# A change to a kernel

A Trainium2 kernel in Tile. Each change is traced through the code before it is run; then its result is given, and at the end why.

## The inputs

From the reference program:

~~~python
D_MODEL = 1024
BATCH = 1
SEQ = 512
DEPTH = 1
HEAD_DIM = 64
MIX_WIDTH = D_MODEL
N_HEADS_A = (MIX_WIDTH // 2) // HEAD_DIM
N_HEADS_B = (MIX_WIDTH // 2) // HEAD_DIM
D_NOPE = HEAD_DIM
D_ROPE = HEAD_DIM // 2
KV_RANK = 2 * HEAD_DIM
V_DIM = HEAD_DIM
IDX_HEADS = 8
IDX_DIM = HEAD_DIM
TOPK_MAX = 256
Q_BLOCK = 128
DILATED_PATTERNS = ((128, 1), (512, 4), (2048, 16))
CROSS_HEADS = 4
CROSS_HEAD_DIM = D_MODEL // CROSS_HEADS
MEM_TOKENS = 256
D_FF = 4 * D_MODEL
ROPE_THETA = 10000.0
NORM_EPS = 1e-6
IN_SIZES = (N_HEADS_A * D_NOPE,
            N_HEADS_A * D_ROPE,
            KV_RANK,
            D_ROPE,
            IDX_HEADS * IDX_DIM,
            IDX_DIM,
            IDX_HEADS,
            3 * N_HEADS_B * HEAD_DIM)
IN_COLS = 512 + 256 + 128 + 32 + 512 + 64 + 8 + 1536 if D_MODEL == 1024 else int(np.sum(IN_SIZES))
DEPTH_2 = 2
GRID_W = 64
CTX_LEN = 256
MIX_WIDTH_2 = D_MODEL
S5_WIDTH = (3 * MIX_WIDTH_2) // 4
S5_H = 16
S5_P = 64
CONV_K = 3
def setup_inputs(seed=0):
    out = dict(first_inputs(seed))
    for name, value in second_inputs(seed + 1).items():
        if name != "x":
            out[name + "_2"] = value
    return out
def setup_inputs(seed=0):
    import zlib
    import numpy as np
    out = dict(_drawn_inputs(seed))
    spreads = {}
    factors = {'norm_mix_g': 3.369,
     'kv_norm_g': 8.0,
     'norm_cross_g': 8.0,
     'norm_mem_g': 8.0,
     'norm_mlp_g': 3.66,
     'norm_final_g': 3.396,
     'ctx_2': 64.0,
     'c_ctx_2': 64.0,
     'norm_g_2': 8.0,
     'ada_b_2': 3.788,
     's5_lam_re_2': 64.0,
     's5_lam_im_2': 38.976,
     's5_log_step_2': 55.712,
     's5_b_re_2': 48.64,
     's5_b_im_2': 45.264,
     's5_c_re_2': 51.76,
     's5_c_im_2': 54.728,
     's5_d_2': 7.582,
     's5_glu_w_2': 2.945,
     's5_glu_b_2': 42.579,
     'pool_scale_2': 40.98,
     'final_g_2': 7.983}
    for name, (base, spread) in spreads.items():
        noise = np.random.default_rng([zlib.crc32(name.encode()), seed]).standard_normal(out[name].shape)
        drawn = base * np.exp(spread * noise) if base else spread * noise
        out[name] = __import__('jax').numpy.asarray(drawn.astype(out[name].dtype))
    for name, factor in factors.items():
        out[name] = (out[name] * factor).astype(out[name].dtype)
    return out
~~~

## The kernel

This version passes the check below. Parts that the changes do not touch are left out, as marked.

~~~python
import math
from itertools import chain
import numpy as np
import concourse.bass as bass
import concourse.tile as tile
from concourse import bacc, mybir
from concourse._compat import with_exitstack
from concourse.bass_utils import run_bass_kernel_spmd
from concourse.masks import make_identity
F32 = mybir.dt.float32
F32R = mybir.dt.float32r
AF = mybir.ActivationFunctionType
OP = mybir.AluOpType
AX = mybir.AxisListType
PSUM = bass.MemoryType.PSUM
S = 512
D = 1024
NB = S // 128
NEG = -1e30
TAKEN = -3e38
def shape_constants():
    f = np.float32
    c = {}
    def rope_tables(d):
        inv = np.power(f(10000.0), -np.arange(0, d, 2, dtype=f) / f(d)).astype(f)
        ang = (np.arange(S, dtype=f)[:, None] * inv[None, :]).astype(f)
        cos, sin = np.cos(ang), np.sin(ang)
        return np.concatenate([cos, cos], 1), np.concatenate([-sin, sin], 1)
    c64, s64 = rope_tables(64)
    c32, s32 = rope_tables(32)
    c["k_rope"] = np.ascontiguousarray(np.concatenate([c64, s64, c32, s32], 1).astype(f))
    p = np.arange(128)[:, None]
    j = np.arange(512)[None, :]
    rel = p + 384 - j
    mult = ((rel >= 0) & (rel <= 128)).astype(np.int64)
    mult += (rel >= 0) & (rel % 4 == 0)
    mult += (rel >= 0) & (rel % 16 == 0)
    with np.errstate(divide="ignore"):
        dm = np.where(mult > 0, 8.0 * np.log(np.maximum(mult, 1)), NEG)
    cm = np.where(rel >= 0, 0.0, NEG)
    c["k_masks"] = np.ascontiguousarray(np.concatenate([dm, cm], 1).astype(f))
    rr, cc = np.divmod(np.arange(S), 64)
    omega = np.power(f(10000.0), -np.arange(256, dtype=f) / f(256)).astype(f)
    ra = (rr.astype(f)[:, None] * omega).astype(f)
    ca = (cc.astype(f)[:, None] * omega).astype(f)
    c["k_pos"] = np.concatenate([np.sin(ra), np.cos(ra), np.sin(ca), np.cos(ca)], 1).astype(f)
    t = np.arange(S).reshape(64, 8).T.ravel()
    w = 2 * np.pi * (np.outer(t, np.arange(S // 2).reshape(32, 8).T.ravel()) % S) / S
    half = np.stack([np.cos(np.pi * t), 0 * t], 1)
    c["k_dft"] = np.concatenate([np.cos(w), half, np.sin(w)], 1).astype(f)
    j = np.arange(64)
    w = 2 * np.pi * (np.outer(j, j) % 64) / 64
    norm = 1.0 / math.sqrt(S * 64)
    eye2 = np.eye(2)
    c["k_chan"] = np.concatenate([np.kron(eye2, np.cos(w)) * norm, -np.kron(eye2, np.sin(w)) * norm], 1).astype(f)
    pool = np.zeros((4, NB, 128, 144))
    for g, win in enumerate((2, 4, 8, 16)):
        m = np.zeros((S, S))
        for q in range(S):
            lo, hi = max(q - win // 2, 0), min(q + win // 2, S)
            m[lo:hi, q] = 1.0 / (hi - lo)
            m[q, q] -= 1.0
        wide = np.zeros((S, S + 16))
        wide[:, 8:-8] = m
        for i in range(NB):
            pool[g, i] = wide[i * 128:(i + 1) * 128, i * 128:i * 128 + 144]
    c["k_pool"] = np.ascontiguousarray(pool.transpose(2, 1, 0, 3).reshape(128, -1).astype(f))
    return c
class Net:
    def __init__(self, ctx, tc, A):
        self.ctx, self.tc, self.nc, self.A = ctx, tc, tc.nc, A
        self.n = 0
    def nm(self, s):
        self.n += 1
        return f"{s}_{self.n}"
    def setup(self):
        ctx, tc, nc, A = self.ctx, self.tc, self.nc, self.A
        P = lambda name, bufs, **k: ctx.enter_context(tc.tile_pool(name=name, bufs=bufs, **k))
        self.const = P("const", 1)
        self.sm = P("sm", 8)
        self.wp = P("wp", 2)
        self.t4 = P("t4", 12)
        self.big = P("big", 9)
        self.ps = P("ps", 1, space=PSUM)
        self.dram = P("dram", 1, space=bass.MemoryType.DRAM)
        self.ident = self.const.tile([128, 128], F32, name="ident")
        make_identity(nc, self.ident)
        self.mhalf = self.const.tile([128, 1], F32, name="mhalf")
        nc.vector.memset(self.mhalf, -0.5)
        self.sides = []
        self.late = []
    def t4k(self, name):
        return self.t4.tile([128, D], F32, tag="t4", name=self.nm(name))
    def b8(self, name, shape, dtype=F32, pool=None):
        return (pool or self.big).tile(list(shape), dtype, tag="b8", name=self.nm(name))
    def wload(self, src, nk, cols, tile=None, parts=1):
        nc = self.nc
        if not isinstance(cols[0], tuple):
            cols = [cols]
        n = sum(b - a for a, b in cols)
        raw = self.wp.tile([128, nk, n], F32, tag="raw", name=self.nm("raw"))
        tile = tile or (lambda what, *a: self.wp.tile(*a, tag=what, name=self.nm(what)))
        hi = tile("whi", [128, nk, n], F32R)
        lo = tile("wlo", [128, nk, n], F32R)
        for j in range(parts):
            u = slice(j * nk // parts, (j + 1) * nk // parts)
            o = 0
            for a, b in cols:
                nc.sync.dma_start(raw[:, u, o:o + b - a],
                                  src[u.start * 128:u.stop * 128, a:b].rearrange("(k p) n -> p k n", p=128))
                o += b - a
            m = max(1024 // n, 1)
            for k in range(u.start, u.stop, m):
                k = slice(k, min(k + m, u.stop))
                nc.scalar.activation(hi[:, k], raw[:, k], AF.Copy)
                nc.vector.tensor_sub(lo[:, k], raw[:, k], hi[:, k].bitcast(F32))
        return hi, lo
    def bank(self, tag, bufs):
        return self.ps.tile([128, 512], F32, tag=tag, bufs=bufs, name=self.nm(tag))
    def mm(self):
        return self.bank("mm", 3)
    def trp(self):
        return self.bank("tr", 2)
    def behind(self, n=200):
        return self.tc.high_priority(offset=-n)
    def step(self):
        for side in self.sides:
            next(side, None)
    def after(self, n, f):
        self.late.append((n, f))
    def flush(self, all=False):
        late, self.late = self.late, []
        for n, f in late:
            if n == 1 or all:
                f()
            else:
                self.late.append((n - 1, f))
    def mm3(self, out, ks, first=True, final=True):
        nc = self.nc
        n = len(ks)
        for i, ((lh, ll), (rh, rl)) in enumerate(ks):
            nc.tensor.matmul(out, lh, rh, start=(first and i == 0), stop=False)
            nc.tensor.matmul(out, lh, rl, start=False, stop=False)
            nc.tensor.matmul(out, ll, rh, start=False, stop=(final and i == n - 1))
    def gemm_tok(self, hT, W, cols, evac, blocks=range(NB), last=1, then=None, ready=(), hold=False):
        nk = len(hT)
        nums = list(range(len(cols)))
        groups = [[n] for n in nums[:len(cols) - last]] + [nums[len(cols) - last:]]
        for g in groups:
            ws = [ready[n] if n < len(ready) else self.wload(W, nk, cols[n]) for n in g]
            self.step()
            for i in blocks:
                for n, w in zip(g, ws):
                    c = cols[n]
                    self.tok(hT, w, i, c[0] if not isinstance(c[0], tuple) else c[0][0], evac)
                if then and g is groups[-1]:
                    then(i)
        if then and not hold:
            self.flush(True)
    def tok(self, hT, w, i, c, evac):
        wh, wl = w
        n = wh.shape[2]
        p = self.mm()[:, :n]
        t = slice(i * 128, i * 128 + 128)
        self.mm3(p, [((h[:, t], l[:, t]), (wh[:, k], wl[:, k])) for k, (h, l) in enumerate(hT)])
        self.flush()
        evac(i, c, n, p)
    def gemm_ch(self, hT, W, cols, evac, first=0, ready=()):
        nk = len(hT)
        nt = hT[0][0].shape[1]
        nums = list(range(len(cols)))
        groups = ([(nums[:first], 2)] if first else []) + [([n], 1) for n in nums[first:]]
        for g, parts in groups:
            ws = [ready[n] if n < len(ready) else self.wload(W, nk, cols[n]) for n in g]
            self.step()
            for q in range(parts):
                t = slice(q * nt // parts, (q + 1) * nt // parts)
                for n, (wh, wl) in zip(g, ws):
                    for m in range(wh.shape[2] // 128):
                        p = self.mm()[:, :nt // parts]
                        u = slice(m * 128, m * 128 + 128)
                        self.mm3(p, [((wh[:, k, u], wl[:, k, u]), (h[:, t], l[:, t])) for k, (h, l) in enumerate(hT)])
                        self.flush()
                        evac(cols[n][0] + m * 128, t, p)
    def gemm_wide(self, hT, W, cols, evac, blocks=range(NB), then=None, ready=(), hold=False):
        nk = len(hT)
        half = nk // 2
        ks = [range(half), range(half, nk)]
        loads = iter(ready)
        load = lambda c, q: next(loads, None) or self.wload(W[q * half * 128:(q + 1) * half * 128], half, c)
        def part(p, i, q, w):
            t = slice(i * 128, i * 128 + 128)
            self.mm3(p, [((hT[k][0][:, t], hT[k][1][:, t]), (w[0][:, k - ks[q][0]], w[1][:, k - ks[q][0]])) for k in ks[q]],
                     q == 0, q == 1)
            self.flush()
        for c in cols:
            n = c[1] - c[0]
            if then and c is cols[-1]:
                ws = [load(c, q) for q in range(2)]
                self.step()
                for i in blocks:
                    p = self.mm()[:, :n]
                    for q in range(2):
                        part(p, i, q, ws[q])
                    evac(i, c[0], n, p)
                    then(i)
                continue
            ps = {}
            for q in range(2):
                w = load(c, q)
                self.step()
                for i in blocks:
# ... lines 213 to 215 left out
                    if q == 1:
                        evac(i, c[0], n, ps[i])
        if then and not hold:
            self.flush(True)
    def row(self, ap, dst, queue=None):
        (queue or self.nc.gpsimd).dma_start(dst, bass.AP(tensor=ap.tensor, offset=ap.offset, ap=[[0, 128], [1, dst.shape[1]]]))
        return dst
    def rms(self, x, n, junk, eps=1e-6):
        nc = self.nc
        ss = self.sm.tile([128, 1], F32, tag="ss", name=self.nm("ss"))
        nc.scalar.activation(junk, x, AF.Square, scale=1.0 / math.sqrt(n), accum_out=ss)
        r = self.sm.tile([128, 1], F32, tag="rinv", name=self.nm("rinv"))
        nc.gpsimd.tensor_scalar(r, ss, eps, 1.0, op0=OP.add, op1=OP.mult)
        nc.gpsimd.tensor_tensor(r, r, self.mhalf, op=OP.pow)
        return r
    def new_T(self, what, nk=8, nt=S, pool=None):
        per = 2048 // nt
        g = [(self.b8(what + "h", (128, per, nt), F32R, pool), self.b8(what + "l", (128, per, nt), F32R, pool))
             for _ in range(nk // per)]
        return g, [(h[:, k], l[:, k]) for h, l in g for k in range(per)]
    def to_T(self, h, parts, i, perm=False):
        nc = self.nc
        t = slice(i * 128, i * 128 + 128)
        per = parts[0][0].shape[1]
        nk = per * len(parts)
        for k0 in range(0, nk, 4):
            p = self.trp().rearrange("p (k t) -> p k t", t=128)
            for k in range(4):
                nc.tensor.transpose(p[:, k], h[:, (k0 + k) * 128:(k0 + k + 1) * 128], self.ident)
            hi, lo = parts[k0 // per]
            k = k0 % per
            if perm:
                f = lambda a: a[:, k:k + 4].rearrange("p a (k c) -> p a c k", k=8)[:, :, i * 16:i * 16 + 16]
                self.split(p.rearrange("p a (c k) -> p a c k", k=8), f(hi), f(lo))
            else:
                self.split(p, hi[:, k:k + 4, t], lo[:, k:k + 4, t])
    def split(self, src, hi, lo):
        self.nc.scalar.activation(hi, src, AF.Copy)
        self.nc.vector.tensor_sub(lo, src, hi.bitcast(F32))
    def norm_T(self, x, g, hT, i, shift=None, perm=False, wait=0):
        nc = self.nc
        h = self.t4k("h")
        r = self.rms(x, D, h)
        nc.vector.scalar_tensor_tensor(h, x, r, g, op0=OP.mult, op1=OP.mult)
        if shift is not None:
            nc.vector.tensor_add(h, h, shift)
        self.after(wait + 1, lambda: self.to_T(h, hT, i, perm))
        if not wait:
            self.flush()
    def gain_row(self, ap):
        return self.row(ap, self.t4k("gain"))
    def rope(self, src, dst, cos, sin, nh, d):
        nc = self.nc
        hd = d // 2
        n = nh * d
        t = self.t4k("rope")
        a = t[:, :n].rearrange("p (h d) -> p h d", d=d)
        b = t[:, 512:512 + n].rearrange("p (h d) -> p h d", d=d)
        nc.vector.tensor_mul(a, src, cos[:, None, :].to_broadcast([128, nh, d]))
        nc.vector.tensor_mul(b[:, :, :hd], src[:, :, hd:], sin[:, None, :hd].to_broadcast([128, nh, hd]))
        nc.vector.tensor_mul(b[:, :, hd:], src[:, :, :hd], sin[:, None, hd:].to_broadcast([128, nh, hd]))
        nc.vector.tensor_add(dst, a, b)
    def load_x(self, i):
        t = self.t4k("x")
        self.nc.sync.dma_start(t, self.A["x"][0, i * 128:(i + 1) * 128, :])
        return t
    def tr(self, srcs, dst, vec=False):
        nc = self.nc
        p = self.trp().rearrange("p (k t) -> p k t", t=128)[:, :len(srcs)]
        m = srcs[0].shape[1]
        for k, s in enumerate(srcs):
            nc.tensor.transpose(p[:m, k], s, self.ident)
        if vec:
            nc.vector.tensor_copy(dst, p[:m])
        else:
            nc.scalar.activation(dst, p[:m], AF.Copy)
    def proj(self):
        nc, A = self.nc, self.A
        W = A["w_in"][0]
        R3 = lambda p, d: p.rearrange("p (h d) -> p h d", d=d)
        ts = [slice(i * 128, i * 128 + 128) for i in range(NB)]
        x = [self.load_x(i) for i in range(0, 1)]
        g = self.row(A["norm_mix_g"][0], self.t4k("gain"), nc.sync)
        x += [self.load_x(i) for i in range(1, 4)]
        hp, hT = self.new_T("hT")
        for i in range(NB):
            self.norm_T(x[i], g, hp, i)
        latent = [((768, 928), (1440, 1512))]
        ws = [self.wload(W, 8, latent[0], parts=4)]
        tab = self.t4k("tab")
        rt = tab[:, :NB * 192].rearrange("p (i n) -> p i n", i=NB)
# ... lines 307 to 325 left out
        self.wi = [None] + [self.sm.tile([128, 8], F32, name=f"wi{i}", bufs=1) for i in range(1, NB)]
        def sbuf(p, n):
            t = self.t4k("pe")
            nc.scalar.activation(t[:, :n], p, AF.Copy)
            return t[:, :n]
# ... lines 331 to 342 left out
            def late():
                pp = self.trp()
                nc.tensor.transpose(pp[:, :128], ckv, self.ident)
                nc.tensor.transpose(pp[:32, 128:256], kr, self.ident)
                nc.tensor.transpose(pp[:, 256:384], t[:, 256:384], self.ident)
                nc.scalar.activation(ckvT[:, ts[i]], pp[:, :128], AF.Copy)
                self.split(pp[:, 256:384], kih[:, ts[i]], kil[:, ts[i]])
                for k in self.kaT:
                    nc.vector.tensor_copy(k[64:96, :, ts[i]], pp[:32, None, 128:256].to_broadcast([32, 4, 128]))
# ... lines 352 to 359 left out
            def late():
                pp = self.trp()[:, :256].rearrange("p (k t) -> p k t", t=128)
                for k in range(2):
                    nc.tensor.transpose(pp[:, k], t[:, k * 128:(k + 1) * 128], self.ident)
                for b in range(2):
                    u, v = slice(64 * b, 64 * b + 64), slice(64 - 64 * b, 128 - 64 * b)
                    hi, lo = [qi[i][w, h + b:h + 4:2] for w in (u, v)]
                    self.split(pp[u], hi, lo)
            self.after(1, late)
        self.gemm_tok(hT, W, latent, e_lat, ready=ws)
        self.gemm_tok(hT, W, cols(928, 1440, 256), e_idx, blocks=range(1, NB))
# ... lines 371 to 381 left out
        def e_b(dst, base):
            def f(i, c, n, p):
                h0 = (c - base) // 64
                t = self.t4k("qkb")[:, :256]
                self.rope(R3(sbuf(p, n), 64), R3(t, 64), c64[i], s64[i], 4, 64)
                self.step()
                self.after(1, lambda: self.tr([t[:, :128], t[:, 128:]], dst[:, h0 // 2:h0 // 2 + 2, ts[i]], vec=bool(i % 2)))
            return f
        def e_v(i, c, n, p):
            c -= 2536
            nc.scalar.activation(self.vb[:, i, c:c + n], p, AF.Copy)
            self.step()
# ... lines 394 to 400 left out
        for _ in self.sides[0]:
# ... lines 402 to 415 left out
            def late():
                pp = self.trp().rearrange("p (k t) -> p k t", t=128)
                for k in range(2):
                    nc.tensor.transpose(pp[:, k], t[:, k * 128:(k + 1) * 128], self.ident)
                for k in range(2):
                    for q in range(4):
                        dst, src = self.qaT[k][64:96, q, ts[i]], pp[q * 32:q * 32 + 32, k]
                        if q % 2:
                            nc.vector.tensor_copy(dst, src)
                        else:
                            nc.scalar.activation(dst, src, AF.Copy)
            self.after(1, late)
        def e_qn(c, t, p):
            q, h = self.qaT[c // 256], c // 64 % 4
            nc.scalar.activation(q[:64, h], p[:64], AF.Copy)
            nc.vector.tensor_copy(q[:64, h + 1], p[64:])
# ... lines 432 to 436 left out
    def index(self, i, qi, acc):
# ... lines 438 to 450 left out
        for j in range(16):
            m8 = self.sm.tile([128, 8], F32, tag="m8", name=self.nm("m8"))
# ... lines 453 to 458 left out
    def soft(self, p, mask, scale, w):
        nc = self.nc
        t = self.t4k("soft")
        s, e = t[:, :w], t[:, 512:512 + w]
        st = self.sm.tile([128, 4], F32, tag="st", name=self.nm("st"))
        nc.vector.tensor_tensor_reduce(s, p, mask, scale=-scale, scalar=3e38, op0=OP.add, op1=OP.min,
                                       accum_out=st[:, 0:1])
        nc.scalar.activation(e, s, AF.Exp, bias=st[:, 0:1], scale=-1.0, accum_out=st[:, 1:2])
        nc.vector.reciprocal(st[:, 2:3], st[:, 1:2])
        nc.vector.tensor_scalar(e, e, st[:, 2:3], None, op0=OP.mult)
        return e
    def attend(self, i, kind):
# ... lines 471 to 488 left out
        def turn(es):
            pt = self.t4k("pt")
            for b, e in enumerate(es):
                pp = self.trp()
                for j in range(i + 1):
                    nc.tensor.transpose(pp[:, j * 128:(j + 1) * 128], e[:, j * 128:(j + 1) * 128], self.ident)
                dst = pt[:, b * 512:b * 512 + w]
                if b:
                    nc.vector.tensor_copy(dst, pp[:, :w])
                else:
                    nc.scalar.activation(dst, pp[:, :w], AF.Copy)
            return pt
        def values(hp, pt):
            if hp == 0:
                o.append(self.bank("pv", 1).rearrange("p (h t) -> p h t", t=128))
            v = self.va if kind else self.vb
            for j in range(i + 1):
                for b in range(2):
                    h = 2 * hp + b
                    nc.tensor.matmul(o[0][64 * b:64 * b + 64, hp], v[:, j, h * 64:h * 64 + 64],
                                     pt[:, b * 512 + j * 128:b * 512 + j * 128 + 128], start=(j == 0), stop=(j == i))
            if hp == 3:
                hi, lo = (self.oa if kind else self.ob)[0][0]
                self.split(o[0], hi[:, :, ts], lo[:, :, ts])
        for hp in range(4):
# ... lines 514 to 516 left out
            def late(hp=hp, es=es):
                pt = turn(es)
                self.after(1, lambda: values(hp, pt))
            self.after(1, late)
    def add_to_x(self, i, c, n, p):
        self.nc.vector.tensor_add(self.x[i][:, c:c + n], p, self.x[i][:, c:c + n])
    def mem_norm(self):
        nc, A = self.nc, self.A
        g = self.gain_row(A["norm_mem_g"][0])
        mp, self.mT = self.new_T("mT", nt=256)
        for i in range(2):
            x = self.t4k("mem")
            nc.sync.dma_start(x, A["mem"][0, i * 128:(i + 1) * 128, :])
            self.norm_T(x, g, mp, i, wait=3 + i)
    def mem_path(self):
        nc, A = self.nc, self.A
        self.kcT = [self.b8("kcT", (128, 8, 256), F32R, self.big2) for _ in range(2)]
        self.vc = self.b8("vc", (128, 2, 1024), pool=self.big2)
        W = A["w_kv_cross"][0]
        self.gemm_ch(self.mT, W, cols(0, D, 256), lambda c, t, p: self.split(p, *[k[:, c // 128] for k in self.kcT]))
        self.gemm_wide(self.mT, W, cols(D, 2 * D, 512),
                       lambda i, c, n, p: nc.scalar.activation(self.vc[:, i, c - D:c - D + n], p, AF.Copy),
                       blocks=range(2))
    def cross(self):
        nc, A = self.nc, self.A
        g = self.gain_row(A["norm_cross_g"][0])
        hp, hT = self.new_T("hc")
        self.gemm_tok(self.oa[1], A["w_out"][0][:512], cols(0, D, 512), self.add_to_x, last=2,
                      then=lambda i: self.norm_T(self.x[i], g, hp, i, wait=2))
        self.mem_path()
        qp, qT = self.new_T("qc")
        def e_q(c, t, p):
            hi, lo = qp[c // 512]
            k = c // 128 % 4
            self.split(p, hi[:, k], lo[:, k])
# ... lines 552 to 557 left out
        def weights(i, h):
            ts = slice(i * 128, i * 128 + 128)
            p = self.bank("sc", 2)[:, :256]
            self.mm3(p, [([t[:, ts] for t in qT[2 * h + k]], [t[:, 2 * h + k] for t in self.kcT]) for k in range(2)])
            return self.soft(p, zero, 1.0 / 16, 256)
        def turn(e):
            pp = self.trp()
            for j in range(2):
                nc.tensor.transpose(pp[:, j * 128:(j + 1) * 128], e[:, j * 128:(j + 1) * 128], self.ident)
            pt = self.t4k("pt")[:, :256]
            nc.scalar.activation(pt, pp[:, :256], AF.Copy)
            return pt
        def values(i, h, pt):
            ts = slice(i * 128, i * 128 + 128)
            if h % 2 == 0:
                o[0] = self.bank("pv", 1).rearrange("p (k t) -> p k t", t=128)
            for k in range(2):
                for j in range(2):
                    c = h * 256 + k * 128
                    nc.tensor.matmul(o[0][:, 2 * (h % 2) + k], self.vc[:, j, c:c + 128], pt[:, j * 128:(j + 1) * 128],
                                     start=(j == 0), stop=(j == 1))
            if h % 2:
                hi, lo = op[h // 2]
                self.split(o[0], hi[:, :, ts], lo[:, :, ts])
# ... lines 582 to 597 left out
        self.gemm_wide(oT, A["w_o_cross"][0], cols(0, D, 512), self.add_to_x,
                       then=lambda i: self.norm_T(self.x[i], g, hp, i, wait=2))
    def mlp(self):
        nc, A = self.nc, self.A
        hT = self.hm
# ... lines 603 to 612 left out
            def e_up(c, t, p):
                k = c // 128 % 4
                w = t.stop - t.start
                b = self.t4k("r")
                r, s = b[:, :w], b[:, 512:512 + w]
                nc.scalar.activation(r, p, AF.Relu)
                nc.scalar.activation(s, r, AF.Square)
                self.split(s, ap[0][:, k, t], ap[1][:, k, t])
# ... lines 621 to 623 left out
        for _ in self.sides.pop():
            pass
        return aT
    def first(self):
        A = self.A
        self.proj()
        self.x = [self.load_x(i) for i in range(NB)]
        self.vectors()
        self.sides = [self.ada()]
        self.mem_norm()
        self.gemm_tok(self.ob[1], A["w_out"][0][512:], cols(0, D, 512), self.add_to_x)
        self.cross()
    def ada(self):
        nc, A = self.nc, self.A
# ... lines 638 to 640 left out
        cond = self.const.tile([128, 2, 8], F32, name="cond")
        ones = self.const.tile([128, 32], F32, name="ones")
# ... lines 643 to 646 left out
        self.adaD = self.dram.tile([2, 6144], F32, name="adaD")
        for g in range(6):
# ... lines 649 to 652 left out
            bt, gt = bg[:, :512], bg[:, 512:]
            rows = lambda t, v: t[64 * v:64 * v + 64].rearrange("(q r) n -> q r n", r=32)[:, 0]
            for v in vs:
                nc.gpsimd.dma_start(rows(bt, v), A["ada_b_2"][layer, part * D:part * D + D].rearrange("(q n) -> q n", q=2))
# ... lines 657 to 659 left out
            for k in range(8):
# ... lines 661 to 668 left out
                if k < 6:
                    yield
            yield
            def late(g=g, part=part, vs=vs, acc=acc, bt=bt, gt=gt):
                n = 64 * len(vs)
                p = self.bank("sc", 2)
                for v in vs:
                    for q in range(2):
                        u = slice(64 * v + 32 * q, 64 * v + 32 * q + 32)
                        nc.tensor.matmul(p[u], ones, acc[v][:, q * 512:q * 512 + 512], start=True, stop=True,
                                         tile_position=(0, u.start))
                nc.vector.tensor_add(bt[:n], p[:n], bt[:n])
# ... lines 681 to 685 left out
    def ada_rows(self, v, layer):
        o = layer * 3072
        return self.row(self.adaD[v, o + D:o + 2 * D], self.t4k("G")), self.row(self.adaD[v, o:o + D], self.t4k("shift"))
    def chunk_major(self, p, UC, m0, n):
        nc = self.nc
        for m in range(128 // n):
            dst = UC[:n, :, m0 + m]
            src = p[m * n:(m + 1) * n].rearrange("p (g h) -> p g h", h=16)
            if m % 2:
                nc.vector.tensor_copy(dst, src)
            else:
                nc.scalar.activation(dst, src, AF.Copy)
    def ctx_norm(self):
        nc, A = self.nc, self.A
        G, shift = self.ada_rows(1, 0)
        hp, self.cT = self.new_T("cx", nt=256)
        for i in range(2):
            x = self.t4k("ctx")
            nc.sync.dma_start(x, A["ctx_2"][0, i * 128:(i + 1) * 128, :])
            self.norm_T(x, G, hp, i, shift, perm=True)
    def s5_inputs(self, hT, w, u, ctx):
        nc = self.nc
        n, nb = (32, 2) if ctx else (64, NB)
        UC = self.b8("UC", (128, 16, 8, 16))
        for i in range(nb):
            self.tok(hT, w, i, 0, lambda i, c, _, p: self.chunk_major(p, UC, 8 // nb * i, n))
        ng = 512 // n
        for g0 in range(0, 16, ng):
            pt = self.trp().rearrange("p (g c) -> p g c", c=n)
            for g in range(ng):
                nc.tensor.transpose(pt[:, g], UC[:n, g0 + g].rearrange("p k h -> p (k h)"), self.ident[:n, :n])
            if ctx:
                nc.scalar.activation(u[:, :, 0:32], pt, AF.Copy)
                nc.vector.tensor_copy(u[:, :, 96:128], pt)
            elif g0:
                nc.vector.tensor_copy(u[:, g0:g0 + ng, 32:96], pt)
            else:
                nc.scalar.activation(u[:, g0:g0 + ng, 32:96], pt, AF.Copy)
    def exp(self, x, scr, minus1):
        nc = self.nc
        V = nc.vector
        n, r, q, f = scr
        xc = f
        V.tensor_scalar(xc, x, -88.0, 88.0, op0=OP.max, op1=OP.min)
        V.tensor_scalar(n, xc, 1.0 / math.log(2.0), 12582912.0, op0=OP.mult, op1=OP.add)
        V.tensor_scalar(n, n, -12582912.0, None, op0=OP.add)
        V.scalar_tensor_tensor(r, n, -0.693359375, xc, op0=OP.mult, op1=OP.add)
        V.scalar_tensor_tensor(r, n, 2.12194440e-4, r, op0=OP.mult, op1=OP.add)
        V.tensor_scalar(q, r, 1.0 / 5040, None, op0=OP.mult)
        for c in (720, 120, 24, 6, 2, 1):
            V.scalar_tensor_tensor(q, q, 1.0 / c, r, op0=OP.add, op1=OP.mult)
        V.tensor_scalar(n, n, 127.0, 8388608.0, op0=OP.add, op1=OP.mult)
        i = r.bitcast(mybir.dt.int32)
        V.tensor_copy(i, n)
        two = i.bitcast(F32)
        V.tensor_mul(q, q, two)
        V.scalar_tensor_tensor(q, two, -1.0 if minus1 else 0.0, q, op0=OP.add, op1=OP.add)
        return q
    def s5_load(self):
        nc, A = self.nc, self.A
        self.bb = bb = self.pp.tile([128, 2, 784], F32, tag="bb", bufs=1, name="bb")
        self.cp = cp = self.pp.tile([128, 2, 768], F32, tag="cp", bufs=1, name="cp")
        nc.vector.memset(bb[:, :, 768:], 0.0)
        for r, ap in enumerate((A["s5_b_re_2"], A["s5_b_im_2"])):
            yield
            for g in range(2):
                for q in range(6):
# ... lines 753 to 755 left out
        for r, ap in enumerate((A["s5_c_re_2"], A["s5_c_im_2"])):
            yield
            for q0 in (0, 3):
                t = self.ptile("c")
# ... lines 760 to 764 left out
                for q in range(3):
                    nc.tensor.transpose(p[:, q * 128:(q + 1) * 128], t[:, q * 128:(q + 1) * 128], self.ident)
                nc.scalar.activation(cp[:, r, q0 * 128:q0 * 128 + 384], p, AF.Copy, scale=(-1.0 if r else 1.0))
        self.ds = ds = self.pp.tile([128, 12], F32, tag="ds", bufs=1, name="ds")
# ... lines 769 to 775 left out
    def s5_tables(self):
        nc, A = self.nc, self.A
        V = nc.vector
        N = 48
# ... lines 780 to 791 left out
        R = lambda t: t.rearrange("p (g q) -> p g q", g=2)
# ... lines 793 to 829 left out
        pw = self.pp.tile([128, 864], F32, tag="pw", bufs=1, name="pw")[:, :864].rearrange("p (r e n) -> p r e n", r=2, e=9)
        kap = self.pp.tile([128, 2, 48], F32, tag="kap", bufs=1, name="kap")
# ... lines 832 to 846 left out
        self.s5A = self.const.tile([128, 2, 2, 24], F32, name="s5A")
        self.s5B = self.const.tile([128, 2, 2, 24], F32, name="s5B")
# ... lines 849 to 869 left out
    def s5_matrices(self, pw, kap):
        nc, A = self.nc, self.A
        V = nc.vector
        self.WinD = self.dram.tile([128, 24, 2, 2, 128], F32, name="WinD")
        self.ED = self.dram.tile([128, 24, 2, 2, 128], F32, name="ED")
        self.WD = self.dram.tile([48, 16, 240], F32, name="WD")
# ... lines 876 to 889 left out
        z0 = self.pp.tile([128, 12, 16], F32, tag="z0", bufs=1, name="z0")
# ... lines 891 to 912 left out
        for d in (1, 0):
            for o in range(3):
                q = 3 * d + o
                for l0 in (0, 4):
# ... lines 917 to 934 left out
                    for m in range(2):
                        for r in range(2):
                            for s in range(4):
                                g = s % 2
                                l = 2 * m + s // 2
                                u = slice(64 * g, 64 * g + 64)
                                n0 = (q * 8 + l0 + l) * 16
                                nc.tensor.matmul(p[32 * s:32 * s + 32, m], bb[u, r, n0:n0 + 32],
                                                 e4[r][u, l, 1 - k0:9 - k0].rearrange("p k h -> p (k h)"),
                                                 start=(r == 0), stop=(r == 1), tile_position=(64 * g, 32 * s))
                    st = pp("lag")[:, :256].rearrange("p (l n) -> p l n", l=2)
                    nc.scalar.activation(st, p, AF.Copy)
                    zl = slice(o * 4 + l0 // 2, o * 4 + l0 // 2 + 2)
                    if d:
                        V.tensor_add(z0[:, zl], p[:, :, 112:], z0[:, zl])
# ... lines 950 to 956 left out
    def vectors(self):
        nc, A = self.nc, self.A
        t = self.t4k("vecs")[:32, :128]
        nc.gpsimd.dma_start(t[0:12], A["conv_w_2"][0].rearrange("k (a p) -> (k a) p", p=128))
        nc.gpsimd.dma_start(t[12:16], A["pool_scale_2"].rearrange("o (a p) -> (o a) p", p=128))
        nc.gpsimd.dma_start(t[16:22], A["s5_glu_b_2"].rearrange("o (a p) -> (o a) p", p=128))
        p = self.trp()
        nc.tensor.transpose(p[:, :22], t[:22], self.ident[:22, :22])
        v = self.const.tile([128, 22], F32, name="vecs")
        nc.vector.tensor_copy(v, p[:, :22])
        self.conv_w, self.pool_s, self.glu_b = v[:, 0:12], v[:, 12:16], v[:, 16:22]
    def prep(self):
        with self.tc.tile_pool(name="pp", bufs=7) as self.pp:
            yield from self.s5_load()
            tables = yield from self.s5_tables()
            yield
            yield
            yield from self.s5_matrices(*tables)
    def ptile(self, name):
        return self.pp.tile([128, 576], F32, tag="pp", name=self.nm(name))
    def nat(self, src, hi, lo):
        f = lambda a: a.rearrange("p (c k) -> p k c", k=8)
        return src.rearrange("p (k c) -> p k c", k=8), f(hi), f(lo)
    def gated(self, gate):
        nc = self.nc
        def f(i, c, n, p):
            t = self.t4k("gt")[:, :n]
            nc.vector.tensor_mul(t, p, gate[:, c:c + n])
            nc.vector.tensor_add(self.x[i][:, c:c + n], t, self.x[i][:, c:c + n])
        return f
    def even_in(self, aT, ws):
        nc, A = self.nc, self.A
        V = nc.vector
        W = A["even_w_in_2"][0]
        gf, G, shift = self.rows
        hp, hT = self.new_T("hl")
        def latent(i):
            x = self.x[i]
            r = self.rms(x, D, self.t4k("junk"))
            pos = self.t4k("pos")
            nc.sync.dma_start(pos, A["k_pos"][i * 128:(i + 1) * 128])
            V.scalar_tensor_tensor(x, x, r, gf, op0=OP.mult, op1=OP.mult)
            V.tensor_add(x, x, pos)
            self.norm_T(x, G, hp, i, shift, perm=True, wait=5)
        self.gemm_tok(aT, A["w_down"][0][7 * 512:], cols(0, D, 512), self.add_to_x, last=2, then=latent, hold=True)
        U = [self.b8("U", (128, 16, 128)) for _ in range(3)]
        ws = ws + [self.wload(W, 8, (512, 768))]
        for ctx, h in ((True, self.cT), (False, hT)):
            for w, u in zip(ws, U):
                self.s5_inputs(h, w, u, ctx)
            self.flush(True)
        return hT, U
    def even(self, hT, U, vpool):
        nc, A = self.nc, self.A
        V = nc.vector
        W = A["even_w_in_2"][0]
        St = vpool.tile([128, 96, 2, 2, 24], F32, name="St")
        fl = St.rearrange("p s d r g -> p (s d r g)")
        def steps(d, j0, dj, n, g0, gn, swap):
            a = ((95 - j0) * 96 + 48 if d else j0 * 96) + g0
            ap = [list(fl.ap[0]), [-96 * dj if d else 96 * dj, n], [-24 if swap else 24, 2], [1, gn]]
            return bass.AP(tensor=fl.tensor, offset=fl.offset + a + (24 if swap else 0), ap=ap)
        def tree(g0, gn):
            mt = [self.t4k("tree"), self.t4k("tree")]
            for lev in range(5):
                h = 1 << lev
                n = 16 // h
                for d in range(2):
                    m1, m2 = mt[d][:, :4 * n * gn].rearrange("p (k m r g) -> k p m r g", k=2, m=n, r=2)
                    to = lambda t: t.to_broadcast([128, n, 2, gn])
                    if lev:
                        P3 = self.s5P[:, lev - 1, :, d * 24 + g0:d * 24 + g0 + gn]
                        a, b = to(P3[:, None, 0:1]), to(P3[:, None, 1:3])
                    else:
                        a, b = [to(t[:, None, d, :, g0:g0 + gn]) for t in (self.s5A, self.s5B)]
                    dst = steps(d, 2 * h - 1, 2 * h, n, g0, gn, False)
                    V.tensor_mul(m1, a, steps(d, h - 1, 2 * h, n, g0, gn, False))
                    V.tensor_mul(m2, b, steps(d, h - 1, 2 * h, n, g0, gn, True))
                    V.tensor_add(m1, m1, dst)
                    V.tensor_add(dst, m1, m2)
        for gp in range(24):
# ... lines 1038 to 1042 left out
            for d in range(2):
                for r in range(2):
                    for g in range(2):
                        u = 64 * (g ^ gp % 2)
                        nc.tensor.matmul(p[u:u + 64, 2 * d + r], win[:, gp % 2, d, r, 64 * g:64 * g + 64],
                                         U[o][:, 8 * g + l, 32 * d:32 * d + 96], start=True, stop=True)
            dst = St[:, :, :, :, gp].rearrange("p s d r -> p (d r) s")
            if gp % 2 and gp < 16:
# ... lines 1051 to 1054 left out
        tree(16, 8)
        def at(d, j, swap=False):
            a = (95 - j) * 96 + 48 if d else j * 96
            ap = [list(fl.ap[0]), [-24, 2] if swap else [24, 2], [1, 24]]
            return bass.AP(tensor=fl.tensor, offset=fl.offset + a + (24 if swap else 0), ap=ap)
        mt = self.const.tile([128, 192], F32, name="scan").rearrange("p (d m r g) -> d m p r g", d=2, m=2, r=2)
        with self.behind(3000):
            for j in range(32, 96):
                for d in range(2):
                    V.tensor_mul(mt[d][0], self.s5A[:, d], at(d, j - 1))
                for d in range(2):
                    V.tensor_mul(mt[d][1], self.s5B[:, d], at(d, j - 1, swap=True))
                for d in range(2):
                    V.tensor_add(mt[d][0], mt[d][0], at(d, j))
# ... lines 1069 to 1071 left out
        def e_z(c, ts, p):
            k = (c - D) // 128
            nc.scalar.activation(sz[k // 4][:, k % 4], p, AF.Silu)
        ub = [self.t4.tile([128, NB, 256], F32R, tag="t4", name=self.nm("ub")) for _ in range(2)]
        def e_ub(i, c, n, p):
            t = self.t4k("ubf")[:, :n]
            nc.scalar.activation(t, p, AF.Copy)
            self.split(t, ub[0][:, i], ub[1][:, i])
# ... lines 1080 to 1083 left out
        for o in range(3):
            T = self.b8("T", (128, 16, 128))
# ... lines 1086 to 1090 left out
        yf = [self.t4.tile([128, 2, 512], F32R, tag="t4", name=self.nm("yf")) for _ in range(2)]
# ... lines 1092 to 1148 left out
        for o in range(3):
            YC = YCs[o]
            for l0 in (0, 4):
                ps = [b[:, :256].rearrange("p (l n) -> p l n", l=2) for b in (self.bank("sc", 2), self.mm())]
                E = self.b8("E", (128, 4, 2, 2, 128))
# ... lines 1154 to 1169 left out
            def late(g_o=ga[o], YC=YC):
                for k0 in (0, 4):
                    p = self.trp()
                    for k in range(4):
                        nc.tensor.transpose(p[:, k * 128:(k + 1) * 128], YC[:, k0 + k].rearrange("p l h -> p (l h)"), self.ident)
                    nc.scalar.activation(g_o.rearrange("p (g k c) -> p k g c", g=2, k=8)[:, k0:k0 + 4],
                                         p.rearrange("p (k g c) -> p k g c", k=4, g=2), AF.Gelu_apprx_tanh)
# ... lines 1177 to 1180 left out
        gh2, gl2 = [self.t4.tile([128, 2, 512], F32R, tag="t4", name=self.nm("ga")) for _ in range(2)]
        for o, (hi, lo) in enumerate(((gh[:, 0:2], gl[:, 0:2]), (gh[:, 2:4], gl[:, 2:4]), (gh2, gl2))):
# ... lines 1183 to 1188 left out
        def e_glu(c, ts, p):
            k = c // 128
            t = self.t4k("sg")[:, :512]
            nc.scalar.activation(t, p, AF.Sigmoid, bias=self.glu_b[:, k:k + 1])
            V.tensor_mul(t, t, sz[k // 4][:, k % 4])
            hi, lo = yp[k // 4]
            self.split(*self.nat(t, hi[:, k % 4], lo[:, k % 4]))
        self.gemm_ch(gT, A["s5_glu_w_2"][0], cols(0, 768, 256), e_glu)
        return yT[:6], gate
    def odd(self, ye, gate, big3):
        nc, A = self.nc, self.A
        V = nc.vector
        W = A["odd_w_in_2"][0]
        ws = [self.wload(W[:512], 4, (0, 512), tile=lambda *a: self.b8(*a, pool=big3))]
        G, shift = self.ada_rows(0, 1)
        hp, hT = self.new_T("h2")
        self.gemm_wide(ye, A["even_w_out_2"][0][:768], cols(0, D, 512), self.gated(gate),
                       then=lambda i: self.norm_T(self.x[i], G, hp, i, shift, wait=2))
        u = self.b8("pu", (128, NB, 512), pool=big3)
        def e_u(i, c, n, p):
            nc.scalar.activation(u[:, i, c:c + n], p, AF.Copy)
        self.gemm_wide(hT, W, [(0, 512)], e_u, ready=ws)
        sz = [self.b8("sz", (128, 4, 512), pool=big3 if k else None) for k in range(2)]
        def e_z(c, ts, p):
            k = (c - 2048) // 128
            nc.scalar.activation(sz[k // 4][:, k % 4], p, AF.Silu)
# ... lines 1215 to 1231 left out
            def late(g=g, t=t):
                p = self.mm()
                nc.tensor.matmul(p, pw[:, g], t[:, :512], start=True, stop=True)
                V.scalar_tensor_tensor(t[:, 512:], p, self.pool_s[:, g:g + 1], sz[0][:, g], op0=OP.mult, op1=OP.mult)
                self.split(t[:, 512:], yp[0][0][:, g], yp[0][1][:, g])
# ... lines 1237 to 1239 left out
        def e_c(c, ts, p):
            nc.scalar.activation(cg[:, c // 128 - 4], p, AF.Copy)
        def e_x(c, ts, p):
            k = c // 128 - 8
            t = self.t4k("conv")
            o = cv[:, k]
            V.memset(t[:, 0:1], 0.0)
            V.memset(t[:, 513:514], 0.0)
            V.tensor_mul(t[:, 1:513], p, cg[:, k])
            w = lambda j: self.conv_w[:, 4 * j + k:4 * j + k + 1]
            nc.scalar.activation(o, t[:, 1:513], AF.Copy, scale=w(1))
            V.scalar_tensor_tensor(o, t[:, 0:512], w(0), o, op0=OP.mult, op1=OP.add)
            V.scalar_tensor_tensor(o, t[:, 2:514], w(2), o, op0=OP.mult, op1=OP.add)
            V.tensor_mul(o, o, sz[1][:, k])
        def e_b(c, ts, p):
            k = c // 128 - 12
            t = self.t4k("yd")[:, :512]
            V.tensor_mul(t, p, cv[:, k])
            self.split(t, yp2[0][0][:, k], yp2[0][1][:, k])
        self.gemm_ch(hT, W, cols(512, 1024, 256), e_c)
        self.gemm_ch(hT, W, cols(1024, 1536, 256), e_x)
        self.gemm_ch(hT, W, cols(1536, 2048, 256), e_b)
        gate = self.row(self.adaD[0, 3072 + 2 * D:3072 + 3 * D], self.t4k("gate"))
        g = self.gain_row(A["final_g_2"])
        self.gemm_wide(yT + yT2, A["odd_w_out_2"][0], cols(0, D, 512), self.gated(gate), then=lambda i: self.finish(i, g))
    def finish(self, i, g):
        nc = self.nc
        x = self.x[i]
        t = self.t4k("out")
        ss = self.sm.tile([128, 3], F32, tag="sf", bufs=4, name=self.nm("sf"))
        for k, u in enumerate((slice(0, 512), slice(512, D))):
            nc.scalar.activation(t[:, u], x[:, u], AF.Square, scale=1.0 / math.sqrt(D), accum_out=ss[:, k:k + 1])
        r = ss[:, 2:3]
        nc.vector.scalar_tensor_tensor(r, ss[:, 0:1], 1e-6, ss[:, 1:2], op0=OP.add, op1=OP.add)
        nc.gpsimd.tensor_tensor(r, r, self.mhalf, op=OP.pow)
        for u in (slice(0, 512), slice(512, D)):
            nc.vector.scalar_tensor_tensor(t[:, u], x[:, u], r, g[:, u], op0=OP.mult, op1=OP.mult)
            nc.sync.dma_start(self.A["out"][0, i * 128:(i + 1) * 128, u], t[:, u])
    def run(self):
        tc = self.tc
        self.setup()
        with tc.tile_pool(name="big2", bufs=4) as self.big2:
            self.first()
        aT = self.mlp()
        with tc.tile_pool(name="wx", bufs=2) as wx:
            held = lambda what, *a: wx.tile(*a, tag=what, name=self.nm(what))
            ws = [self.wload(self.A["even_w_in_2"][0], 8, c, held) for c in cols(0, 512, 256)]
            S = self.even_in(aT, ws)
        with tc.tile_pool(name="st", bufs=1) as vpool:
            ye = self.even(*S, vpool)
        with tc.tile_pool(name="big3", bufs=4) as big3:
            self.odd(*ye, big3)
def cols(a, b, n):
    return [(c, min(c + n, b)) for c in range(a, b, n)]
NAMES = ("x mem norm_mix_g w_in kv_norm_g w_uk w_uv w_out norm_cross_g norm_mem_g w_q_cross w_kv_cross w_o_cross "
         "norm_mlp_g w_up w_down norm_final_g c_2 ctx_2 c_ctx_2 norm_g_2 ada_w_2 ada_b_2 even_w_in_2 even_w_out_2 "
         "s5_lam_re_2 s5_lam_im_2 s5_log_step_2 s5_b_re_2 s5_b_im_2 s5_c_re_2 s5_c_im_2 s5_d_2 s5_glu_w_2 s5_glu_b_2 "
         "fnet_w_2 odd_w_in_2 odd_w_out_2 pool_w_2 pool_scale_2 conv_w_2 final_g_2").split()
@with_exitstack
def tile_kernel(ctx, tc, A):
    Net(ctx, tc, A).run()
def kernel(**inputs):
    arrays = {n: np.asarray(inputs[n]) for n in NAMES}
    arrays.update(shape_constants())
    nc = bacc.Bacc("TRN2", target_bir_lowering=False, num_devices=1)
    A = {n: nc.dram_tensor(n + "_dram", list(a.shape), mybir.dt.from_np(a.dtype), kind="ExternalInput").ap()
         for n, a in arrays.items()}
    A["out"] = nc.dram_tensor("out_0_dram", [1, S, D], F32, kind="ExternalOutput").ap()
    with tile.TileContext(nc) as tc:
        tile_kernel(tc, A)
    r = run_bass_kernel_spmd(nc, [{n + "_dram": a for n, a in arrays.items()}], core_ids=[0])
    return r.results[0]["out_0_dram"]
~~~

## The check

Each version is built for the chip and then run in the instruction-level simulator with its race detector on. The run must end, and the outputs must be finite and agree with the reference within bounds. A version can fail by a data race, a semaphore race, a deadlock, NaN or inf, wrong values, a read of memory that it has not written, or a refusal by the build. The simulator fills memory that was never written with NaN and refuses most reads of bytes that still belong to an earlier tile. Tile gives a tile its slot at its first write; tiles of one tag take their slots in the order in which the code first writes them, while other ready work may be reordered; a deadlock over slots is found when the kernel is built. The race detector takes semaphore waits and drains, with what follows from them, as order. Queue order serves between TensorE's matmuls and transposes, except in the row-tile case below; on another engine it does not order a compute instruction's write after an earlier compute instruction's read, whatever the distance. It also counts as data races, when nothing orders them, two engines on one PSUM bank and 32-partition quadrant, reads included; two matmuls from different row tiles of one tiling mode into one bank and quadrant; and two Pool instructions in which different Q7 cores both read or both write the same 16 partitions, the cores being counted from each operand's start partition. A wait on an engine's compute instruction covers its earlier compute instructions. Most reads of SBUF or PSUM bytes last written under another tensor's name are refused, padding included.

## Change 1, to the kernel above

~~~diff
--- before.py
+++ after.py
@@ -85,6 +85,8 @@
         self.dram = P("dram", 1, space=bass.MemoryType.DRAM)
         self.ident = self.const.tile([128, 128], F32, name="ident")
         make_identity(nc, self.ident)
+        self.order = self.const.tile([128, 128], F32, name="order")
+        nc.vector.tensor_copy(self.order.rearrange("p (k c) -> p c k", k=8), self.ident.rearrange("p (c k) -> p c k", k=8))
         self.mhalf = self.const.tile([128, 1], F32, name="mhalf")
         nc.vector.memset(self.mhalf, -0.5)
         self.sides = []
@@ -241,12 +243,16 @@
         for k0 in range(0, nk, 4):
             p = self.trp().rearrange("p (k t) -> p k t", t=128)
             for k in range(4):
-                nc.tensor.transpose(p[:, k], h[:, (k0 + k) * 128:(k0 + k + 1) * 128], self.ident)
+                u = slice((k0 + k) * 128, (k0 + k + 1) * 128)
+                if perm:
+                    nc.tensor.matmul(p[:, k], h[:, u], self.order, start=True, stop=True)
+                else:
+                    nc.tensor.transpose(p[:, k], h[:, u], self.ident)
             hi, lo = parts[k0 // per]
             k = k0 % per
             if perm:
-                f = lambda a: a[:, k:k + 4].rearrange("p a (k c) -> p a c k", k=8)[:, :, i * 16:i * 16 + 16]
-                self.split(p.rearrange("p a (c k) -> p a c k", k=8), f(hi), f(lo))
+                f = lambda a: a[:, k:k + 4].rearrange("p a (k c) -> p a k c", k=8)[:, :, :, i * 16:i * 16 + 16]
+                self.split(p.rearrange("p a (k c) -> p a k c", k=8), f(hi), f(lo))
             else:
                 self.split(p, hi[:, k:k + 4, t], lo[:, k:k + 4, t])
     def split(self, src, hi, lo):
@@ -709,6 +715,8 @@
         UC = self.b8("UC", (128, 16, 8, 16))
         for i in range(nb):
             self.tok(hT, w, i, 0, lambda i, c, _, p: self.chunk_major(p, UC, 8 // nb * i, n))
+            if i < nb - 1:
+                yield
         ng = 512 // n
         for g0 in range(0, 16, ng):
             pt = self.trp().rearrange("p (g c) -> p g c", c=n)
@@ -721,6 +729,7 @@
                 nc.vector.tensor_copy(u[:, g0:g0 + ng, 32:96], pt)
             else:
                 nc.scalar.activation(u[:, g0:g0 + ng, 32:96], pt, AF.Copy)
+        yield
     def exp(self, x, scr, minus1):
         nc = self.nc
         V = nc.vector
@@ -998,13 +1007,19 @@
             V.scalar_tensor_tensor(x, x, r, gf, op0=OP.mult, op1=OP.mult)
             V.tensor_add(x, x, pos)
             self.norm_T(x, G, hp, i, shift, perm=True, wait=5)
-        self.gemm_tok(aT, A["w_down"][0][7 * 512:], cols(0, D, 512), self.add_to_x, last=2, then=latent, hold=True)
         U = [self.b8("U", (128, 16, 128)) for _ in range(3)]
+        ctx = chain(*[self.s5_inputs(self.cT, w, u, True) for w, u in zip(ws, U)])
+        def block(i):
+            latent(i)
+            next(ctx)
+        self.gemm_tok(aT, A["w_down"][0][7 * 512:], cols(0, D, 512), self.add_to_x, last=2, then=block, hold=True)
         ws = ws + [self.wload(W, 8, (512, 768))]
-        for ctx, h in ((True, self.cT), (False, hT)):
-            for w, u in zip(ws, U):
-                self.s5_inputs(h, w, u, ctx)
-            self.flush(True)
+        for _ in self.s5_inputs(self.cT, ws[2], U[2], True):
+            pass
+        parts = [self.s5_inputs(hT, w, u, False) for w, u in zip(ws, U)]
+        for n in (0, 0, 0, 1, 1, 1, 0, 1, 2, 2, 2, 2):
+            next(parts[n])
+        self.flush(True)
         return hT, U
     def even(self, hT, U, vpool):
         nc, A = self.nc, self.A
@@ -1301,7 +1316,7 @@
 def kernel(**inputs):
     arrays = {n: np.asarray(inputs[n]) for n in NAMES}
     arrays.update(shape_constants())
-    nc = bacc.Bacc("TRN2", target_bir_lowering=False, num_devices=1)
+    nc = bacc.Bacc("TRN2", target_bir_lowering=False, num_devices=1, dynamic_dma_scratch_size=8192)
     A = {n: nc.dram_tensor(n + "_dram", list(a.shape), mybir.dt.from_np(a.dtype), kind="ExternalInput").ap()
          for n, a in arrays.items()}
     A["out"] = nc.dram_tensor("out_0_dram", [1, S, D], F32, kind="ExternalOutput").ap()
~~~

### Trace

1. The hunks in order.
 - `setup`: new const tile `order` [128,128] F32, written by a VectorE copy of a permuted view of `ident`.
 - `to_T`: with `perm`, four matmuls against `order` replace transposes into the `tr` bank; both views of the split become `(k c)`.
 - `s5_inputs`: becomes a generator that yields after every block except the last, and once after the transposes. It uses `UC`, `u`, and tags `b8`, `mm`, `tr`.
 - `even_in`: `U` is created earlier; two context inputs run inside the last down-projection through `block`; the third runs after it; the latent inputs are interleaved as (0,0,0,1,1,1,0,1,2,2,2,2). The `flush(True)` between context and latent work is gone, and one remains at the end.
 - `kernel`: `dynamic_dma_scratch_size=8192`.

2. `order`. The copy gives order[p, 16k+c] = ident[p, 8c+k]. Views are [128,16,8] on both sides, 4-byte, in SBUF, legal for VectorE. `make_identity` writes `ident` first and Tile orders the read after it. Growth is 512 bytes per partition.

3. `to_T` with `perm`. `matmul(p[:, k], h[:, u], self.order)` gives p[m, n] = sum over t of h[t, m]*order[t, n]. Column 16k+c receives token 8c+k. For example, column 17 (k=1, c=1) takes token 9. The old view sent source position 8c+k to (c, k); the new view sends 16k+c to (k, c). Both reach destination column k*(nt/8) + 16i + c. With nt=512, block i=0 fills 0..15, 64..79, ..., 448..463, and block i=3 fills 48..63, 112..127, ..., 496..511. Each matmul has 128 output columns, its own columns of one bank, and start=stop=True with nothing accumulated later. The Trainium skill (PSUM page) says `first_mm` clears bits and not data, so the neighbouring results stay. Shapes and values close.

4. Is the number of `next(ctx)` calls right? `ws` has two entries there, so `zip` makes two generators. With nb=2, each does: block 0, yield; block 1, transposes, write of `u`, yield. That is four yields for four calls of `block`. Trip 0 runs w0 block 0, trip 1 w0 block 1 and U0, trip 2 w1 block 0, trip 3 w1 block 1 and U1. No StopIteration arises. The latent calls number four for each part: (0) occurs four times, (1) four times, (2) four times. Closed.

5. Slots of `b8`, nine in `big`. The printed lines show cT with two tiles, aT with k from 512 rows and so two tiles, and hl with four. With U0 these are nine when to_T(0) has written hl. UC of w1, in trip 2, must then wait for aT. aT frees after the trip 3 matmuls. Can these run? They need two `mm` banks while the context product holds one; the tag has three. They do not depend on UC, and ready work may be reordered. No cycle is seen; the `mlp` lines that own aT are partly left out, so this rests on the printed part.

6. When is each deferred `to_T` traced? `norm_T(..., wait=5)` registers n=6 and runs on the sixth `flush`. `tok` issues `mm3`, then flushes once, then evacuates. Each trip of the down-projection has two `tok` calls before `then(i)`, and `next(ctx)` adds one.
 - Entry 0: trip 0 context 1; trip 1 gives 2, 3 and context 4; trip 2 gives 5, 6. Traced in trip 2.
 - Entry 1: likewise traced in trip 3.
 - Entry 2: trip 2 context 1; trip 3 gives 2, 3 and context 4; the third context input gives 5, 6. Traced there.
 - Entry 3: trip 3 context 1; the third context input gives 2, 3; three more are owed.
 `hold=True` skips the flush at the end of `gemm_tok`, and `wload` has none.

7. Does the first latent product wait for entry 3? `next(parts[0])` calls `tok(hT, w, 0, ...)`, with t = 0:128. Its flush is number 4 for entry 3, block 1 gives 5, and block 2 gives 6. to_T(3) is therefore traced after the matmuls of blocks 0, 1 and 2 of w0. If block i held only the tokens of block i, this order would be safe, since block 3 comes later as the seventh call.

8. Does block i hold only those tokens? By step 3, columns 0:128 of `hT` are k=0 and k=1 with all 64 chunks. `chunk_major` agrees: m0 = 2i, and rows `p[m * 64:(m + 1) * 64]` go to `UC[:64, :, 2i+m]`. Columns 48..63 and 112..127 belong to token block 3. Nothing has written them in the hl tiles when the matmuls of `parts[0]` block 0 read them; the same holds for 176..191 and 240..255 in block 1, and 304..319 and 368..383 in block 2.

9. Can Tile put the write first? It draws dependencies from traced order. The write traced later becomes a write after read, which holds it behind the reads. Before the change, `self.flush(True)` after the context pass traced all remaining `to_T` before any latent `tok`; that line is gone, and the new one stands after all parts. The hl tiles are slots of `big` that earlier tiles used, so the bytes are another tile's or unwritten.

10. Remaining places. The third context input reads only `cT`, complete before `even_in`. `parts[1]` starts after to_T(3) and reads full columns. A smaller scratch affects the Pool queue's descriptor ring; the printed Pool DMAs are rows of 128 runs and small tables, and the Trainium skill (debugging page) names overflow as a hang cause but gives no count for this setting. It stays a lesser doubt.

11. Weighing. The slot order of step 5 and the scratch size are possible faults only. The read in step 8 happens on every schedule: the matmuls of `parts[0]` blocks 0 to 2 read hl columns that only a later-traced `to_T(3)` writes. The forecast is a refused read of bytes never written, or still another tile's, in the hl tiles.

Verdict before the run: it reads memory that it has not written, or goes out of bounds (chance of passing: 3 in 100).

### Result

The version read memory that it had not written, or went out of bounds.

~~~text
RuntimeError: Attempt to read data for sbuf tensor hlh_1453_8448 (id: 977) accessed memory that's potentially conflicting with
  - hmh_924_4759 (line 97, id: 597)
~~~

## Trying a fix

Steps 7 to 9 found it: the refused read of `hlh_1453_8448` (id 977) is a latent product reading columns that `to_T(3)` has not written, where `hmh_924_4759` (line 97, id 597) still stands. All deferred `to_T` must be traced before `parts` starts.

~~~diff
--- before.py
+++ after.py
@@ -1017,4 +1017,5 @@
         for _ in self.s5_inputs(self.cT, ws[2], U[2], True):
             pass
+        self.flush(True)
         parts = [self.s5_inputs(hT, w, u, False) for w, u in zip(ws, U)]
         for n in (0, 0, 0, 1, 1, 1, 0, 1, 2, 2, 2, 2):
~~~

The added flush traces `to_T(3)` after the third context input and before the first latent matmul, so Tile orders every write of the hl tiles before its reads. It adds no tile and keeps the order of first writes in `b8`, since all hl tiles are first written by `to_T(0)`. The two `tr` banks are taken in the same order. Remaining doubts are the smaller scratch and a later fault that the refusal hid. Chance of passing: 91 in 100.

The patched version passed the check.

The run confirms that the added `self.flush(True)` before `parts` cures the fault in the simulator; the patched version was not run on a chip. It gives up only the spacing of `to_T(3)` among the latent products and keeps the change's other parts. By the printed lines the later `self.flush(True)` then finds nothing deferred. The refusal names no instruction, so "a latent product" comes from the code. The smaller scratch was not tested alone.

## Why change 1 failed

Tile draws dependencies from traced order, so a write traced after a read cannot feed it; it is only held behind it. Before the change, the six `tok` calls of the three context inputs came after the last `latent(i)`, so their six flushes traced `to_T(3)` ahead of the latent products, and the `self.flush(True)` after them found nothing deferred. The change leaves only three flushes there, one in trip 3 and two in the third context input, and it also removes the `self.flush(True)` that would have traced the remaining entry. By the code, a chip would multiply stale bytes in the failing version (not run). The first refused read is likely the latent block 0 matmul.

The trace in hindsight. The cause was reached by the right route: steps 6 to 8 decided it, and they hold on a recount. Step 9 is wrong to credit the old `self.flush(True)` with tracing the remaining `to_T`: by the printed lines the six context flushes had already traced them all, and none remained. Step 5 rested on the left-out `mlp` lines, and step 10 on the unprinted call of `ctx_norm`. The first run settled the slot doubt as far as the build goes, since the program reached the simulator, and the patched version then ran to its end. `dynamic_dma_scratch_size=8192` is unchanged in the patched version, so it did not fail this check; on a chip it is not run.

To carry over. When work deferred by a flush count is reordered, the calls that flush it are moved, or its `flush(True)` is removed, count the flushes up to the last deferred write and compare with the first reader. With a permuted layout, check which columns that reader takes, because its first block can already need the last block's write.
